# A change to a kernel

A Trainium2 kernel in raw Bass. Each change is traced through the code before it is run; then its result is given, and at the end why.

## The inputs

From the reference program:

~~~python
D_MODEL = 1024
BATCH = 1
SEQ = 256
DEPTH = 1
HEAD_DIM = 64
MOBA_HEADS = 8
SB_HEADS = 8
MOBA_WIDTH = MOBA_HEADS * HEAD_DIM
SB_WIDTH = SB_HEADS * HEAD_DIM
MOBA_BLOCK = 256
MOBA_TOPK = 3
MOBA_Q_CHUNK = 16
SB_Q_BLOCK = 128
MEM_TOKENS = 256
X_HEADS = 4
X_HEAD_DIM = 128
X_WIDTH = X_HEADS * X_HEAD_DIM
D_FF = 4 * D_MODEL
IN_COLS = 3 * MOBA_WIDTH + 3 * SB_WIDTH + 2 * D_MODEL
RMS_EPS = 1e-6
NEG = -1e30
kernel_name = "hybrid_moba_stickbreak_gated_block"
_drawn_inputs = setup_inputs
def setup_inputs(seed: int = 0) -> dict:
    key = jax.random.key(seed)
    ks = jax.random.split(key, 20)
    def w(k, shape, fan_in):
        return jax.random.normal(k, shape, jnp.float32) * (fan_in ** -0.5)
    def gain(k, shape):
        return 1.0 + 0.02 * jax.random.normal(k, shape, jnp.float32)
    L = DEPTH
    return {
        "x": jax.random.normal(ks[0], (BATCH, SEQ, D_MODEL), jnp.float32),
        "mem": jax.random.normal(ks[1], (BATCH, MEM_TOKENS, D_MODEL), jnp.float32),
        "g_mix": gain(ks[2], (L, D_MODEL)),
        "w_in": w(ks[3], (L, D_MODEL, IN_COLS), D_MODEL),
        "w_br_moba": w(ks[4], (L, MOBA_WIDTH, D_MODEL), MOBA_WIDTH),
        "w_br_sb": w(ks[5], (L, SB_WIDTH, D_MODEL), SB_WIDTH),
        "w_out": w(ks[6], (L, D_MODEL, D_MODEL), D_MODEL),
        "g_cross": gain(ks[7], (L, D_MODEL)),
        "g_mem": gain(ks[8], (L, D_MODEL)),
        "w_xq": w(ks[9], (L, D_MODEL, X_WIDTH), D_MODEL),
        "w_xkv": w(ks[10], (L, D_MODEL, 2 * X_WIDTH), D_MODEL),
        "w_xo": w(ks[11], (L, X_WIDTH, D_MODEL), X_WIDTH),
        "g_mlp": gain(ks[12], (L, D_MODEL)),
        "w_up": w(ks[13], (L, D_MODEL, D_FF), D_MODEL),
        "w_down": w(ks[14], (L, D_FF, D_MODEL), D_FF),
        "g_final": gain(ks[15], (D_MODEL,)),
    }
def setup_inputs(seed=0):
    import zlib
    import numpy as np
    out = dict(_drawn_inputs(seed))
    spreads = {}
    factors = {'g_mix': 5.273, 'g_cross': 8.0, 'g_mem': 8.0, 'g_mlp': 9.989, 'g_final': 8.056}
    for name, (base, spread) in spreads.items():
        noise = np.random.default_rng([zlib.crc32(name.encode()), seed]).standard_normal(out[name].shape)
        drawn = base * np.exp(spread * noise) if base else spread * noise
        out[name] = __import__('jax').numpy.asarray(drawn.astype(out[name].dtype))
    for name, factor in factors.items():
        out[name] = (out[name] * factor).astype(out[name].dtype)
    return out
~~~

## The kernel

This version passes the check below. Parts that the changes do not touch are left out, as marked.

~~~python
import concourse.bass as bass
from concourse import mybir
from contextlib import ExitStack
P = 128
def weight_chunks(width, xw, d, ff):
    qkv, at = 3 * width, {}
    cols = [("w_in", 0, 8, base + 256 * j, 256) for base in (0, qkv) for j in range(4)]
    cols += [("w_in", 4 * j, 4, base, 512) for base in (2 * width, qkv + 2 * width) for j in range(2)]
    at["gate"] = len(cols)
    cols += [("w_in", 0, 8, 2 * qkv + 256 * j, 256) for j in range(2 * d // 256)]
    mem_k = [("w_xkv", 0, 8, 256 * j, 256) for j in range(2)]
    mem_v = [("w_xkv", 4 * j, 4, xw, 512) for j in range(2)]
    at["mem_k0"] = len(cols)
    cols += [mem_k[0]]
    at["branch"] = len(cols)
    cols += [(w, 0, 4, 512 * n, 512) for n in range(2) for w in ("w_br_moba", "w_br_sb")]
    at["out"] = len(cols)
    cols += [("w_out", 2 * j, 2, 0, 1024) for j in range(4)]
    at["mem_k1"], at["mem_v0"], at["xq"], at["mem_v1"] = (len(cols) + j for j in (0, 1, 2, 4))
    cols += [mem_k[1], mem_v[0]] + [("w_xq", 0, 8, 256 * j, 256) for j in range(2)] + [mem_v[1]]
    at["xo"] = len(cols)
    cols += [("w_xo", 2 * j, 2, 0, 1024) for j in range(2)]
    at["up"] = len(cols)
    pairs = ff // 256
    up = [("w_up", 0, 8, 256 * i, 256) for i in range(pairs)]
    down = [("w_down", 2 * i, 2, 0, d) for i in range(pairs)]
    cols += [up[0]]
    for i in range(1, pairs):
        cols += [up[i], down[i - 1]]
    cols += [down[-1]]
    return cols, at
def hybrid_layer(nc, x, xT, mem, memT, gains, g_final, weights, ff, out):
    fp32, f32r = mybir.dt.float32, mybir.dt.float32r
    ACT, ALU = mybir.ActivationFunctionType, mybir.AluOpType
    AX = mybir.AxisListType.X
    SEQ, D = x.shape[1], x.shape[2]
    TOK = SEQ // P
    KT = D // P
    HEADS, DH = 8, 64
    WIDTH = HEADS * DH
    XH, XDH = 4, 128
    XW = XH * XDH
    RING, RAW = 4, 6
    CH = 2048
    PAIRS = ff // (2 * P)
    EPS, NEG = 1e-6, -1e30
    assert (SEQ, TOK, KT) == (256, 2, 8)
    chunks, at_chunk = weight_chunks(WIDTH, XW, D, ff)
    GATE0, BR0, OUT0, XQ0, XO0, UP0 = (at_chunk[n] for n in ("gate", "branch", "out", "xq", "xo", "up"))
    MK = [at_chunk["mem_k0"], at_chunk["mem_k1"]]
    MV = [at_chunk["mem_v0"], at_chunk["mem_v1"]]
    LOOP0 = UP0 + 3
    LAST = len(chunks) - 1
    BODY = 12
    PEEL = (LAST - LOOP0) % BODY
    LOOP0 += PEEL
    ITERS = (LAST - LOOP0) // BODY
    assert (BODY % RING, BODY % RAW, PEEL % 4) == (0, 0, 0) and LAST == UP0 + 2 * PAIRS - 1
    X_PIECES = [(0, 1), (1, 2), (2, 4), (4, 6), (6, 8)]
    PIECES = [(0, *p) for p in X_PIECES] + [(1, k, k + 2) for k in range(0, 8, 2)] + [(2, 0, 4), (2, 4, 8)]
    def piece_no(i):
        return sum(k1 < KT for _, _, k1 in PIECES[:i + 1])
    ctx = ExitStack()
    with ctx:
        at = [(nc.sbuf_base + 31) // 32 * 32]
        def place(name, shape, dt=fp32, over=None):
            size = 4
            for s in shape[1:]:
                size *= s
            offset = at[0] if over is None else over
            t = nc.alloc_sbuf_tensor_at(name, shape, dt, offset=offset)
            if over is None:
                at[0] += (size + 31) // 32 * 32
            return t, offset
        def sb(name, shape, dt=fp32, over=None):
            return place(name, shape, dt, over)[0]
        def sem(name):
            return ctx.enter_context(nc.semaphore(name))
        raw, o = place("raw", [P, RAW, CH])
        w_lo = sb("w_lo", [P, RAW, CH], f32r, over=o)
        w_hi = sb("w_hi", [P, RING, CH], f32r)
        res = sb("res", [P, TOK, D])
        hT_hi = sb("hT_hi", [P, KT, SEQ], f32r)
        hT_lo = sb("hT_lo", [P, KT, SEQ], f32r)
        mT_hi = sb("mT_hi", [P, KT, SEQ], f32r)
        mT_lo = sb("mT_lo", [P, KT, SEQ], f32r)
        qkT, o = place("qkT", [P, 16, SEQ])
        zeros = sb("zeros", [P, P], over=o)
        xT_raw = sb("xT_raw", [P, KT, SEQ], over=o + 8192)
        mixT_hi = sb("mixT_hi", [P, KT, SEQ], f32r, over=o)
        mixT_lo = sb("mixT_lo", [P, KT, SEQ], f32r, over=o + 8192)
        xqT = sb("xqT", [P, XH, SEQ], over=o)
        v_tok, o = place("v_tok", [P, TOK, 2 * WIDTH])
        mkT = sb("mkT", [P, XH, SEQ], over=o)
        mv_tok = sb("mv_tok", [P, TOK, XW], over=o + 4096)
        gfin = sb("gfin", [P, D], over=o)
        gateT, o = place("gateT", [P, 16, SEQ])
        xs = sb("xs", [P, TOK, D], over=o)
        memT_raw = sb("memT_raw", [P, KT, SEQ], over=o)
        mem_tok = sb("mem_tok", [P, TOK, D], over=o + 8192)
        aT_hi = sb("aT_hi", [P, 8, SEQ], f32r)
        aT_lo = sb("aT_lo", [P, 8, SEQ], f32r)
        alibi, o = place("alibi", [P, HEADS, SEQ])
        mo_u = sb("mo_u", [P, 2, 384])
        mo_pT = sb("mo_pT", [P, 2, 384])
        sb_aT = sb("sb_aT", [P, 2, 384])
        sb_t, o_t = place("sb_t", [P, 2, 384])
        sp_hi = sb("sp_hi", [P, 2, 384], f32r, over=o_t)
        sb_sp, o_sp = place("sb_sp", [P, 2, 384])
        sp_lo = sb("sp_lo", [P, 2, 384], f32r, over=o_sp)
        gated_a = sb("gated_a", [P, 2, 512], over=o)
        gated_b = sb("gated_b", [P, 2, 512], over=o + 4096)
        x_p = sb("x_p", [P, XH, 512], over=o)
        x_pT = sb("x_pT", [P, XH, 512], over=o + 8192)
        relu = sb("relu", [P, 2, 512], over=o)
        relu2 = sb("relu2", [P, 2, 512], over=o + 4096)
        ident = sb("ident", [P, P])
        neg_ones_r = sb("neg_ones_r", [P, P], f32r)
        neg_ones = neg_ones_r[:, :].bitcast(fp32)
        ident_r = sb("ident_r", [P, P], f32r)
        neg_tri_r = sb("neg_tri_r", [P, P], f32r)
        future_r = sb("future_r", [P, 2, P], f32r)
        gT = sb("gT", [P, 32])
        rstd_diag = sb("rstd_diag", [P, SEQ])
        rstd_row = sb("rstd_row", [P, 2, SEQ])
        mem_row = sb("mem_row", [P, 2, SEQ])
        half = sb("half", [P, 2])
        stat = sb("stat", [P, 5, 2])
        var = sb("var", [P, 5, 2])
        rstd = sb("rstd", [P, 5, 2])
        mo_max = sb("mo_max", [P, 4])
        mo_nmax = sb("mo_nmax", [P, 4])
        mo_sum = sb("mo_sum", [P, 4])
        mo_rsum = sb("mo_rsum", [P, 4])
        x3_ms = sb("x3_ms", [P, TOK, 2])
        x_scale = sb("x_scale", [P, 2])
        x_max = sb("x_max", [P, XH, 2])
        x_bias = sb("x_bias", [P, XH, 2])
        x_sum = sb("x_sum", [P, XH, 2])
        x_rsum = sb("x_rsum", [P, XH, 2])
        assert at[0] <= nc.sbuf_usable_end
        X, MEM, X1, X2, X3 = range(5)
        G_MIX, G_CROSS, G_MEM, G_MLP = range(0, 32, 8)
        banks = ctx.enter_context(nc.psum_tensor("bank", [P, 8, 512], fp32))
        bank = [banks[:, i, :] for i in range(8)]
        MO_S, MO_PT, SB_Z, ATT_O = (2, 3), (6, 3), (4, 5), 7
        WARM_UP = 8
        V_BANKS, MV_BANKS, X_S, X_PT = ((0, 1), (6, 7)), (5, 2), (0, 1, 3, 6), (7, 4, 3, 6)
        X_ROW_BANK, MEM_ROW_BANK = 7, 1
        x_in = [sem(f"x_in{t}") for t in range(TOK)]
        xT_in = [sem(f"xT_in{q}") for q in range(len(X_PIECES))]
        piece_in = [sem(f"piece_in{i}") for i in range(len(PIECES))]
        piece_hi, piece_lo = sem("piece_hi"), sem("piece_lo")
        diag_ready, row_done, row_ready = sem("diag_ready"), sem("row_done"), sem("row_ready")
        gains_in, memT_in, mem_in, gfin_in = sem("gains_in"), sem("memT_in"), sem("mem_in"), sem("gfin_in")
        raw_in = [sem(f"raw_in{s}") for s in range(RAW)]
        stored = sem("stored")
        ident_ready, masks_ready, alibi_ready = sem("ident_ready"), sem("masks_ready"), sem("alibi_ready")
        zeros_ready = sem("zeros_ready")
        pool_step, dve_step = sem("pool_step"), sem("dve_step")
        w_hi_ready, w_lo_ready, w_used = sem("w_hi_ready"), sem("w_lo_ready"), sem("w_used")
        half_ready, sumsq_act, sumsq_dve = sem("half_ready"), sem("sumsq_act"), sem("sumsq_dve")
        rstd_ready = sem("rstd_ready")
        NAMES = {X: "x", MEM: "mem", X1: "x1", X2: "x2"}
        transposed = {n: sem(f"{NAMES[n]}_transposed") for n in (X1, X2)}
        hi_done = {n: sem(f"{s}_hi_done") for n, s in NAMES.items()}
        lo_done = {n: sem(f"{s}_lo_done") for n, s in NAMES.items()}
        qk_evac, v_evac, gate_evac = sem("qk_evac"), sem("v_evac"), sem("gate_evac")
        mo_s, mo_biased, mo_exp, mo_normed = sem("mo_s"), sem("mo_biased"), sem("mo_exp"), sem("mo_normed")
        mo_t, mo_pt = sem("mo_t"), sem("mo_pt")
        sb_z, sb_abs, sb_e, sb_ln = sem("sb_z"), sem("sb_abs"), sem("sb_e"), sem("sb_ln")
# ... lines 172 to 179 left out
        x_t, x_pt, x_av, xo_hi, xo_lo = sem("x_t"), sem("x_pt"), sem("x_av"), sem("xo_hi"), sem("xo_lo")
        u_relu, u_sq, u_hi, u_lo = sem("u_relu"), sem("u_sq"), sem("u_hi"), sem("u_lo")
        tile_done, x3_ready, gained = sem("tile_done"), sem("x3_ready"), sem("gained")
        fin, fin_act = sem("fin"), sem("fin_act")
        block = ctx.enter_context(nc.Block())
        @block.sync
        def _(sp):
            def load(c, slot, used=None):
                if used is not None:
                    sp.wait_ge(w_used, used)
                sp.dma_start(raw[:, slot, :], weights[bass.ds(c, 1), :, :].rearrange("c p n -> (c p) n"))\
                    .then_inc(raw_in[slot], 16)
            def load_piece(i):
                c, k0, k1 = PIECES[i]
                cols = slice(k0 * 256, k1 * 256)
                sp.dma_start(raw[:, c, cols], weights[c, :, cols]).then_inc(raw_in[c] if k1 == KT else piece_in[i], 16)
            for q, (k0, k1) in enumerate(X_PIECES):
                sp.dma_start(xT_raw[:, k0:k1, :], xT[:, k0:k1, :]).then_inc(xT_in[q], 16)
                load_piece(q)
            for i in range(len(X_PIECES), len(PIECES)):
                load_piece(i)
            load(3, 3)
            for t in range(TOK):
                sp.dma_start(res[:, t, :], x[0, t * P:(t + 1) * P, :]).then_inc(x_in[t], 16)
            for c in range(4, LOOP0):
                load(c, c % RAW, c - RAW + 1 if c >= RAW else None)
                if c == 8:
                    sp.dma_start(mem_tok[:, :, :], mem[0, :, :].rearrange("(t p) d -> p t d", p=P)).then_inc(mem_in, 16)
                if c == 9:
                    sp.wait_ge(sumsq_act, 1)
                    sp.wait_ge(sumsq_dve, 1)
                    sp.dma_start(memT_raw[:, :, :], memT[:, :, :]).then_inc(memT_in, 16)
            with sp.Fori(0, ITERS) as i:
                for c in range(LOOP0, LOOP0 + BODY):
                    load(BODY * i + c, c % RAW, BODY * i + (c - RAW + 1))
            load(LAST, LAST % RAW, LAST - RAW + 1)
            sp.wait_ge(x_av, XH)
            sp.dma_start(gfin[:, :], g_final.rearrange("(a d) -> a d", a=1).to_broadcast([P, D])).then_inc(gfin_in, 16)
            for t in range(TOK):
                sp.wait_ge(fin, t + 1)
                if t == TOK - 1:
                    sp.wait_ge(fin_act, 1)
                sp.dma_start(out[0, t * P:(t + 1) * P, :], xs[:, t, :]).then_inc(stored, 16)
            sp.wait_ge(stored, 16 * TOK)
        @block.gpsimd
        def _(pool):
            steps = [0]
            def step(ins):
                steps[0] += 1
                ins.then_inc(pool_step, 1)
                pool.wait_ge(pool_step, steps[0])
            nc.gpsimd.memset(half[:, :], -0.5).then_inc(half_ready, 1)
            step(nc.gpsimd.memset(ident[:, :], 0.0))
            nc.gpsimd.affine_select(out=ident[:, :], in_=ident[:, :], compare_op=ALU.not_equal, fill=1.0, base=0,
                                    pattern=[[-1, P]], channel_multiplier=1).then_inc(ident_ready, 1)
            def rsqrt(n, t0=0, t1=TOK):
                step(nc.gpsimd.tensor_scalar(var[:, n, t0:t1], stat[:, n, t0:t1], 1.0 / D, EPS, ALU.mult, ALU.add))
                nc.gpsimd.tensor_tensor(rstd[:, n, t0:t1], var[:, n, t0:t1], half[:, t0:t1], ALU.pow)\
                    .then_inc(rstd_ready, 1)
            pool.wait_ge(half_ready, 1)
            pool.wait_ge(sumsq_act, 1)
            pool.wait_ge(sumsq_dve, 1)
            rsqrt(X)
            step(nc.gpsimd.memset(neg_ones, -1.0))
            nc.gpsimd.affine_select(out=neg_tri_r[:, :], in_=neg_ones, compare_op=ALU.is_ge, fill=0.0, base=0,
                                    pattern=[[-1, P]], channel_multiplier=1).then_inc(masks_ready, 1)
            step(nc.gpsimd.memset(future_r[:, :, :].bitcast(fp32), 0.0))
            step(nc.gpsimd.affine_select(out=future_r[:, :, :], in_=future_r[:, :, :].bitcast(fp32),
                                         compare_op=ALU.is_gt, fill=NEG, base=0, pattern=[[0, 2], [1, P]],
                                         channel_multiplier=-1))
            nc.gpsimd.tensor_copy(ident_r[:, :], ident[:, :]).then_inc(masks_ready, 1)
            step(nc.gpsimd.iota(alibi[:, 0, :], pattern=[[1, SEQ]], base=-P, channel_multiplier=-1,
                                allow_small_or_imprecise_dtypes=True))
            for h in range(HEADS - 1, -1, -1):
                step(nc.gpsimd.tensor_scalar(alibi[:, h, :], alibi[:, 0, :], 2.0 ** (-8.0 * (h + 1) / HEADS), 0.0,
                                             ALU.mult, ALU.add))
            for h in range(HEADS):
                last = nc.gpsimd.affine_select(out=alibi[:, h, :], in_=alibi[:, h, :], compare_op=ALU.is_ge, fill=NEG,
                                               base=P, pattern=[[-1, SEQ]], channel_multiplier=1)
                last.then_inc(alibi_ready, 1)
            pool.wait_ge(sumsq_dve, 2)
            rsqrt(MEM)
            pool.wait_ge(sumsq_dve, 3)
            rsqrt(X1)
            for t in range(TOK):
                pool.wait_ge(sumsq_act, 2 * t + 3)
                step(nc.gpsimd.tensor_scalar(var[:, X3, t:t + 1], x3_ms[:, t, 0:1], x3_ms[:, t, 1:2], EPS, ALU.add,
                                             ALU.add))
                nc.gpsimd.tensor_tensor(rstd[:, X3, t:t + 1], var[:, X3, t:t + 1], half[:, 0:1], ALU.pow)\
                    .then_inc(rstd_ready, 1)
        T_AT = {X1: [(b, m) for b in (0, 1, 6, 7) for m in range(2)],
                X2: [(0, 0), (1, 0), (7, 0), (4, 0), (2, 0), (2, 1), (3, 0), (3, 1)]}
        def t_tile(n, k):
            b, m = T_AT[n][k]
            return bank[b][:, SEQ * m:SEQ * m + SEQ]
        def bank_full(n, k):
            return 1 + max(j for j in range(KT) if T_AT[n][j][0] == T_AT[n][k][0])
        def flat(t):
            return t.rearrange("p b t -> p (b t)")
        @block.scalar
        def _(act):
            copy = nc.scalar.activation
            nc.scalar.preload_act_table_set("natural_log_exp_and_others")
            act.dma_start(gT[:, :], gains[:, :]).then_inc(gains_in, 16)
            def split_hi(slot, rslot, arrived, used):
                act.wait_ge(raw_in[rslot], arrived)
                if used is not None:
                    act.wait_ge(w_used, used)
                copy(w_hi[:, slot, :], raw[:, rslot, :], ACT.Copy).then_inc(w_hi_ready, 1)
            def split(c):
                split_hi(c % RING, c % RAW, 16 * (c // RAW + 1), c - RING + 1 if c >= RING else None)
            def high_T(n, k, dst, g):
                act.wait_ge(transposed[n], bank_full(n, k))
                copy(dst[:, k, :], t_tile(n, k), ACT.Copy, scale=gT[:, g + k:g + k + 1]).then_inc(hi_done[n], 1)
            def high_in(n, k, dst, whole, g):
                copy(dst[:, k, :], whole[:, k, :], ACT.Copy, scale=gT[:, g + k:g + k + 1])\
                    .then_inc(hi_done[n], 1)
            def split_piece(i):
                c, k0, k1 = PIECES[i]
                cols = slice(k0 * 256, k1 * 256)
                act.wait_ge(raw_in[c] if k1 == KT else piece_in[i], 16)
                copy(w_hi[:, c, cols], raw[:, c, cols], ACT.Copy)\
                    .then_inc(w_hi_ready if k1 == KT else piece_hi, 1)
            act.wait_ge(gains_in, 16)
            for q, (k0, k1) in enumerate(X_PIECES):
                act.wait_ge(xT_in[q], 16)
                for k in range(k0, k1):
                    high_in(X, k, hT_hi, xT_raw, G_MIX)
                split_piece(q)
            for i in range(len(X_PIECES), len(PIECES)):
                split_piece(i)
            split(3)
            act.wait_ge(x_in[0], 16)
            copy(xs[:, 0, :], res[:, 0, :], ACT.Square, accum_out=stat[:, X, 0:1]).then_inc(sumsq_act, 1)
            for c in range(4, 12):
                split(c)
            act.wait_ge(rstd_ready, 1)
            def v_out(b):
                act.wait_ge(w_used, 10 + 2 * b)
                for t in range(TOK):
                    copy(v_tok[:, t, b * WIDTH:(b + 1) * WIDTH], bank[V_BANKS[b][t]][:, :], ACT.Copy,
                         scale=rstd[:, X, t:t + 1]).then_inc(v_evac, 1)
            def att_high(p):
                act.wait_ge(sb_av, p + 1)
                copy(aT_hi[:, p:p + 5:4, :], bank[ATT_O].rearrange("p (b q) -> p b q", b=2), ACT.Copy)\
                    .then_inc(att_hi, 1)
            def softplus_exp(p):
                act.wait_ge(sb_z, p + 1)
                if p:
                    act.wait_ge(sb_c, p)
                copy(sb_t[:, :, :], banks[:, SB_Z[0]:SB_Z[1] + 1, 0:384], ACT.Abs).then_inc(sb_abs, 1)
                act.wait_ge(sb_abs, p + 1)
                copy(sb_t[:, :, :], sb_t[:, :, :], ACT.Exp, scale=-1.0).then_inc(sb_e, 1)
                act.wait_ge(sb_e, p + 1)
                copy(sb_t[:, :, :], sb_t[:, :, :], ACT.Ln, bias=1.0).then_inc(sb_ln, 1)
                act.wait_ge(mo_biased, p + 1)
                for i in range(2):
                    for q, (a, b) in enumerate(((0, 128), (128, 384))):
                        last = copy(mo_u[:, i, a:b], mo_u[:, i, a:b], ACT.Exp,
                                    bias=mo_nmax[:, 2 * i + q:2 * i + q + 1],
                                    accum_out=mo_sum[:, 2 * i + q:2 * i + q + 1])
                last.then_inc(mo_exp, 1)
                act.wait_ge(sb_raw, p + 1)
                copy(sp_hi[:, :, :], sb_sp[:, :, :], ACT.Copy).then_inc(sp_hi_done, 1)
            act.wait_ge(memT_in, 16)
            split(12)
            softplus_exp(0)
            v_out(0)
            split(13)
            for k in range(KT):
                high_in(MEM, k, mT_hi, memT_raw, G_MEM)
                if k == KT // 2:
                    split(14)
            v_out(1)
            split(15)
            for p in range(HEADS // 2):
                act.wait_ge(sb_c, p + 1)
                if p:
                    act.wait_ge(sb_av, p)
                copy(sb_aT[:, :, :], banks[:, SB_Z[0]:SB_Z[1] + 1, 0:384], ACT.Exp).then_inc(sb_exp, 1)
                split(GATE0 + 2 * p + 4)
                if p + 1 < HEADS // 2:
# ... lines 362 to 365 left out
            for n in range(2):
                for b in range(2):
                    s = gateT[:, 8 * b + 4 * n:8 * b + 4 * n + 4, :]
                    copy(s, s, ACT.Sigmoid).then_inc(sig_ready, 1)
                if n == 0:
                    split(24)
            for j in range(4):
                act.wait_ge(mixed, j + 1)
                copy(flat(mixT_hi[:, 2 * j:2 * j + 2, :]), gated_a[:, j % 2, :], ACT.Copy).then_inc(mix_hi, 1)
                if j == 1:
                    split(25)
# ... lines 377 to 383 left out
            for k in range(KT):
                high_T(X1, k, hT_hi, G_CROSS)
            split(32)
            split(33)
            for j in range(2):
                act.wait_ge(w_used, XQ0 + j + 1)
                copy(flat(xqT[:, 2 * j:2 * j + 2, :]), bank[(7, 4)[j]][:, :], ACT.Copy).then_inc(xq_evac, 1)
                if j == 0:
                    split(34)
            for h in range(XH):
                act.wait_ge(x_biased, h + 1)
                for t in range(TOK):
                    last = copy(x_p[:, h, SEQ * t:SEQ * t + SEQ], bank[X_S[h]][:, SEQ * t:SEQ * t + SEQ], ACT.Exp,
                                bias=x_bias[:, h, t:t + 1], scale=x_scale[:, t:t + 1],
                                accum_out=x_sum[:, h, t:t + 1])
# ... lines 399 to 401 left out
            for t in range(TOK):
                copy(mv_tok[:, t, :], bank[MV_BANKS[t]][:, :], ACT.Copy, scale=rstd[:, MEM, t:t + 1])\
                    .then_inc(mv_evac, 1)
            split(35)
            for p in range(2):
                act.wait_ge(x_av, 2 * p + 2)
                copy(flat(aT_hi[:, 2 * p:2 * p + 2, :]), bank[p][:, :], ACT.Copy).then_inc(xo_hi, 1)
            split(36)
            split(37)
            split(38)
            for k in range(KT):
                high_T(X2, k, hT_hi, G_MLP)
            split(39)
            def square_relu(b, used, relu_free, mine):
                act.wait_ge(w_used, used)
                if relu_free is not None:
                    act.wait_ge(u_sq, relu_free)
                copy(relu[:, b, :], bank[b][:, :], ACT.Relu).then_inc(u_relu, 1)
                act.wait_ge(u_relu, mine)
                copy(flat(aT_hi[:, 4 + 2 * b:6 + 2 * b, :]), relu[:, b, :], ACT.Square).then_inc(u_hi, 1)
            square_relu(0, UP0 + 1, None, 1)
            square_relu(1, UP0 + 2, None, 2)
            def mlp_steps(first, n, i=0):
                for c in range(first, first + n, 2):
                    for d in (c + 1, c + 2):
                        split_hi(d % RING, d % RAW, 16 * (BODY // RAW) * i + 16 * (d // RAW + 1),
                                 BODY * i + (d - RING + 1))
                    u = (c - UP0 + 1) // 2
                    square_relu(u % 2, BODY * i + (c + 1), BODY // 2 * i + (u - 1), BODY // 2 * i + (u + 1))
# ... lines 431 to 433 left out
            for t in range(TOK):
                for c in range(2):
                    act.wait_ge(x3_ready, 2 * t + c + 1)
                    copy((relu, relu2)[t][:, c, :], res[:, t, 512 * c:512 * c + 512], ACT.Square, scale=D ** -0.5,
                         accum_out=x3_ms[:, t, c:c + 1]).then_inc(sumsq_act, 1)
            act.wait_ge(gained, 4)
            act.wait_ge(rstd_ready, 5)
            copy(xs[:, 1, D // 2:D], xs[:, 1, D // 2:D], ACT.Copy, scale=rstd[:, X3, 1:2]).then_inc(fin_act, 1)
        @block.vector
        def _(dve):
            steps = [0]
            def step(ins):
                steps[0] += 1
                ins.then_inc(dve_step, 1)
                dve.wait_ge(dve_step, steps[0])
            sub = ALU.subtract
            def low(dst, whole, high):
                return nc.vector.tensor_tensor(dst, whole, high.bitcast(fp32), sub)
            def split_lo(slot, rslot, hi):
                dve.wait_ge(w_hi_ready, hi)
                low(w_lo[:, rslot, :], raw[:, rslot, :], w_hi[:, slot, :]).then_inc(w_lo_ready, 1)
            def split(c):
                split_lo(c % RING, c % RAW, c + 1)
            def low_T(n, k, hi, lo, g):
                dve.wait_ge(hi_done[n], bank_full(n, k))
                nc.vector.scalar_tensor_tensor(lo[:, k, :], t_tile(n, k), gT[:, g + k:g + k + 1],
                                               hi[:, k, :].bitcast(fp32), ALU.mult, sub).then_inc(lo_done[n], 1)
            def sum_squares(scratch, src, n, t):
                return nc.vector.tensor_tensor_reduce(out=scratch, in0=src, in1=src, scale=1.0, scalar=0.0,
                                                      op0=ALU.mult, op1=ALU.add, accum_out=stat[:, n, t:t + 1])
            def low_in(n, k, hi, lo, whole, g):
                dve.wait_ge(hi_done[n], k + 1)
                nc.vector.scalar_tensor_tensor(lo[:, k, :], whole[:, k, :], gT[:, g + k:g + k + 1],
                                               hi[:, k, :].bitcast(fp32), ALU.mult, sub).then_inc(lo_done[n], 1)
            def split_piece(i):
                c, k0, k1 = PIECES[i]
                cols = slice(k0 * 256, k1 * 256)
                dve.wait_ge(*((w_hi_ready, c + 1) if k1 == KT else (piece_hi, piece_no(i))))
                low(w_lo[:, c, cols], raw[:, c, cols], w_hi[:, c, cols])\
                    .then_inc(w_lo_ready if k1 == KT else piece_lo, 1)
            def diagonal(n, rows):
                dve.wait_ge(rstd_ready, rows)
                for t in range(TOK):
                    last = nc.vector.tensor_scalar(rstd_diag[:, t * P:(t + 1) * P], ident[:, :], rstd[:, n, t:t + 1],
                                                   -1.0, ALU.mult, ALU.mult)
                last.then_inc(diag_ready, 1)
            def spread(dst, b, rows):
                dve.wait_ge(row_done, rows)
                for j in range(2):
                    last = nc.vector.tensor_copy(dst[:, j, :], bank[b][:, 0:SEQ])
                last.then_inc(row_ready, 1)
            nc.vector.memset(zeros[:, :], 0.0).then_inc(zeros_ready, 1)
            dve.wait_ge(gains_in, 16)
            for q, (k0, k1) in enumerate(X_PIECES):
                for k in range(k0, k1):
                    low_in(X, k, hT_hi, hT_lo, xT_raw, G_MIX)
                split_piece(q)
            for i in range(len(X_PIECES), len(PIECES)):
                split_piece(i)
            split(3)
            dve.wait_ge(x_in[1], 16)
            sum_squares(xs[:, 1, :], res[:, 1, :], X, 1).then_inc(sumsq_dve, 1)
            dve.wait_ge(ident_ready, 1)
            diagonal(X, 1)
            split(4)
            spread(rstd_row, X_ROW_BANK, 1)
            dve.wait_ge(row_ready, 1)
            for c in range(8):
                dve.wait_ge(w_used, c + 1)
                nc.vector.scalar_tensor_tensor(flat(qkT[:, 2 * c:2 * c + 2, :]), bank[c][:, :],
                                               DH ** -0.5 if c % 4 < 2 else 1.0, flat(rstd_row[:, :, :]),
                                               ALU.mult, ALU.mult).then_inc(qk_evac, 1)
                split(c + 5)
            dve.wait_ge(mem_in, 16)
            for t in range(TOK):
                last = sum_squares(mem_tok[:, t, :], mem_tok[:, t, :], MEM, t)
            last.then_inc(sumsq_dve, 1)
            def att_low(p):
                dve.wait_ge(att_hi, p + 1)
                low(aT_lo[:, p:p + 5:4, :], bank[ATT_O].rearrange("p (b q) -> p b q", b=2), aT_hi[:, p:p + 5:4, :])\
                    .then_inc(att_lo, 1)
            def scores(p):
# ... lines 516 to 518 left out
                for i in range(2):
                    for q, (a, b, c) in enumerate(((0, 128, 128), (128, 384, 0))):
                        last = nc.vector.tensor_tensor_reduce(out=mo_u[:, i, a:b], in0=bank[MO_S[i]][:, a:b],
                                                              in1=alibi[:, 2 * p + i, c:SEQ], scale=1.0, scalar=-3e38,
# ... lines 523 to 531 left out
                for i in range(2):
                    for q, (a, b) in enumerate(((0, 128), (128, 384))):
                        last = nc.vector.tensor_scalar(mo_u[:, i, a:b], mo_u[:, i, a:b],
                                                       mo_rsum[:, 2 * i + q:2 * i + q + 1], None, ALU.mult)
                last.then_inc(mo_normed, 1)
                dve.wait_ge(sp_hi_done, p + 1)
                low(sp_lo[:, :, :], sb_sp[:, :, :], sp_hi[:, :, :]).then_inc(sp_lo_done, 1)
            dve.wait_ge(alibi_ready, HEADS)
            scores(0)
            diagonal(MEM, 2)
            split(13)
            for k in range(KT):
                low_in(MEM, k, mT_hi, mT_lo, memT_raw, G_MEM)
                if k == KT // 2:
                    split(14)
            split(15)
            spread(mem_row, MEM_ROW_BANK, 2)
            def gate_out(h):
                dve.wait_ge(w_used, GATE0 + h + 1)
                nc.vector.tensor_tensor(flat(gateT[:, 2 * h:2 * h + 2, :]), bank[h % 2][:, :],
                                        flat(rstd_row[:, :, :]), ALU.mult).then_inc(gate_evac, 1)
# ... lines 553 to 568 left out
            def mem_k_out(i, b):
                dve.wait_ge(row_ready, 2)
                dve.wait_ge(w_used, MK[i] + 1)
                nc.vector.tensor_tensor(flat(mkT[:, 2 * i:2 * i + 2, :]), bank[b][:, :], flat(mem_row[:, :, :]),
                                        ALU.mult).then_inc(mk_evac, 1)
            mem_k_out(0, 3)
            for j in range(4):
# ... lines 576 to 588 left out
                dve.wait_ge(mix_hi, j + 1)
                low(flat(mixT_lo[:, 2 * j:2 * j + 2, :]), gated_a[:, jj, :], flat(mixT_hi[:, 2 * j:2 * j + 2, :]))\
                    .then_inc(mix_lo, 1)
                if j == 1:
# ... lines 593 to 596 left out
            def wait_tile(t, c, n, used):
                i = 2 * t + c
                dve.wait_ge(*((tile_done, 3 * n + i + 1) if i < 3 else (w_used, used)))
            def add_residual(n, used, banks, done):
                for t in range(TOK):
                    for c in range(2):
                        wait_tile(t, c, n, used)
                        s = res[:, t, 512 * c:512 * c + 512]
                        last = nc.vector.tensor_tensor(s, bank[banks[2 * t + c]][:, :], s, ALU.add)
                    last.then_inc(done, 1)
# ... lines 607 to 609 left out
            for k in range(KT):
                low_T(X1, k, hT_hi, hT_lo, G_CROSS)
            split(32)
            dve.wait_ge(x1_ready, TOK)
# ... lines 614 to 619 left out
            for h in range(XH):
                dve.wait_ge(x_s, h + 1)
                step(nc.vector.tensor_reduce(x_max[:, h, :], bank[X_S[h]][:, :].rearrange("p (t k) -> p t k", t=TOK),
                                             axis=AX, op=ALU.max))
                nc.vector.scalar_tensor_tensor(x_bias[:, h, :], x_max[:, h, :], -1.0, x_scale[:, :], ALU.mult,
                                               ALU.mult).then_inc(x_biased, 1)
# ... lines 626 to 648 left out
            def square_low(b, n):
                dve.wait_ge(u_relu, n)
                nc.vector.tensor_tensor(relu2[:, b, :], relu[:, b, :], relu[:, b, :], ALU.mult).then_inc(u_sq, 1)
                dve.wait_ge(u_sq, n)
                dve.wait_ge(u_hi, n)
                low(flat(aT_lo[:, 4 + 2 * b:6 + 2 * b, :]), relu2[:, b, :], flat(aT_hi[:, 4 + 2 * b:6 + 2 * b, :]))\
                    .then_inc(u_lo, 1)
# ... lines 656 to 663 left out
            def mlp_steps(first, n, i=0):
                for c in range(first, first + n, 2):
                    for d in (c + 1, c + 2):
                        split_lo(d % RING, d % RAW, BODY * i + (d + 1))
                    u = (c - UP0 + 1) // 2
                    square_low(u % 2, BODY // 2 * i + (u + 1))
# ... lines 670 to 672 left out
            def x3(t, c):
                wait_tile(t, c, 2, LAST + 1)
                s = res[:, t, 512 * c:512 * c + 512]
                nc.vector.scalar_tensor_tensor(s, bank[(2, 3, 5, 6)[2 * t + c]][:, :], rstd[:, X2, t:t + 1], s,
                                               ALU.mult, ALU.add).then_inc(x3_ready, 1)
            def gain(t, c):
                s = slice(512 * c, 512 * c + 512)
                dve.wait_ge(x3_ready, TOK * t + c + 1)
                nc.vector.tensor_tensor(xs[:, t, s], res[:, t, s], gfin[:, s], ALU.mult).then_inc(gained, 1)
            def normed(t, cols):
                dve.wait_ge(gained, 2 * t + 2)
                dve.wait_ge(rstd_ready, 4 + t)
                nc.vector.tensor_scalar(xs[:, t, cols], xs[:, t, cols], rstd[:, X3, t:t + 1], None, ALU.mult)\
                    .then_inc(fin, 1)
            dve.wait_ge(gfin_in, 16)
            for t in range(TOK):
                for c in range(2):
# ... lines 690 to 695 left out
        def _(pe):
            mm, tr = nc.tensor.matmul, nc.tensor.transpose
            def weights_T(c, xh, xl, k0, nk, outs, used, kt_wait=None, between=None):
                cols = CH // nk
                if used is not None:
                    pe.wait_ge(w_lo_ready, used)
                order = [(k, m) for m in range(len(outs)) for k in range(nk)]
                if kt_wait:
# ... lines 704 to 715 left out
                last.then_inc(w_used, 1)
            def weights_move(chunk, xh, xl, k0, nk, outs, used, start, stop, tiles=False, between=None):
                cols = CH // nk
                wh, wl = w_hi[:, chunk % RING, :], w_lo[:, chunk % RAW, :]
                pe.wait_ge(w_lo_ready, used)
                for t in range(TOK):
                    for cs in ([[0], [1]] if tiles else [range(cols // 512)]):
# ... lines 723 to 733 left out
            def halves(b):
                return [bank[b][:, 0:SEQ], bank[b][:, SEQ:2 * SEQ]]
            def transpose_stream(n, src, ready):
                for t in range(TOK):
                    pe.wait_ge(ready, t + 1)
                    for k in range(KT):
                        last = tr(t_tile(n, k)[:, t * P:(t + 1) * P], src[:, t, k * P:(k + 1) * P], ident[:, :])
                        if t == TOK - 1:
                            last.then_inc(transposed[n], 1)
# ... lines 743 to 745 left out
            def pieces_of(c):
                def wait(k):
                    if c == 0:
                        pe.wait_ge(lo_done[X], k + 1)
                    for i, (chunk, k0, k1) in enumerate(PIECES):
                        if (chunk, k0) == (c, k):
                            pe.wait_ge(*((w_lo_ready, c + 1) if k1 == KT else (piece_lo, piece_no(i))))
                return wait
            def spread_rstd(b, n):
                pe.wait_ge(masks_ready, 1)
                pe.wait_ge(diag_ready, n)
                mm(bank[b][:, 0:SEQ], neg_ones, rstd_diag[:, :], start=True, stop=True).then_inc(row_done, 1)
# ... lines 758 to 797 left out
            def gate(h, m):
                c = GATE0 + h
                for kk in range(KT):
                    a = kk * 256 + m * P
                    wh, wl = w_hi[:, c % RING, a:a + P], w_lo[:, c % RAW, a:a + P]
                    for n, (w, v) in enumerate(((wh, hT_hi), (wh, hT_lo), (wl, hT_hi))):
                        last = mm(halves(h % 2)[m], w, v[:, kk, :], start=kk == 0 and n == 0,
                                  stop=kk == KT - 1 and n == 2)
                return last
            def attended(p):
                o = bank[ATT_O]
                for b, a_ in enumerate((mo_pT, sb_aT)):
                    if b == 1:
                        pe.wait_ge(sb_exp, p + 1)
                    for kt, (qa, qb, ka, kb) in enumerate(((0, 256, 0, 256), (128, 256, 256, 384))):
                        for i in range(2):
                            v0 = b * WIDTH + DH * (2 * p + i)
                            last = mm(o[DH * i:DH * i + DH, SEQ * b + qa:SEQ * b + qb], v_tok[:, kt, v0:v0 + DH],
                                      a_[:, i, ka:kb], start=b == 0 and kt == 0, stop=kt == 1, skip_group_check=True)
                last.then_inc(sb_av, 1)
            for p in range(HEADS // 2):
                if p == 0:
                    pe.wait_ge(v_evac, 2)
                    spread_rstd(MEM_ROW_BANK, 2)
                else:
                    pe.wait_ge(gate_evac, 2 * p - 1)
                pe.wait_ge(w_lo_ready, GATE0 + 2 * p + 1)
                gate(2 * p, 0)
                gate(2 * p, 1).then_inc(w_used, 1)
                pe.wait_ge(sp_lo_done, p + 1)
                for i in range(2):
                    z = bank[SB_Z[i]]
                    for sp in (sp_hi, sp_lo):
                        mm(z[:, 128:256], neg_ones_r[:, :], sp[:, i, 256:384], start=False, stop=False,
                           skip_group_check=True)
                    mm(z[:, 0:384], neg_tri_r[:, :], sp_hi[:, i, :], start=False, stop=False, skip_group_check=True)
# ... lines 834 to 842 left out
                t.then_inc(mo_t, 1)
                pe.wait_ge(*((gate_evac, 2 * p) if p else (row_ready, 2)))
                pe.wait_ge(w_lo_ready, GATE0 + 2 * p + 2)
                gate(2 * p + 1, 0)
                if p + 1 < HEADS // 2:
# ... lines 848 to 880 left out
            def cross_scores(p):
                pe.wait_ge(xq_evac, p + 1)
                for h in (2 * p, 2 * p + 1):
                    for t in range(TOK):
                        last = mm(bank[X_S[h]][:, SEQ * t:SEQ * t + SEQ], xqT[:, h, t * P:(t + 1) * P], mkT[:, h, :],
                                  start=True, stop=True)
                    last.then_inc(x_s, 1)
            weights_T(XQ0, hT_hi, hT_lo, 0, KT, halves(7), XQ0 + 1)
            weights_T(XQ0 + 1, hT_hi, hT_lo, 0, KT, halves(4), XQ0 + 2, None, lambda: cross_scores(0))
            weights_move(MV[1], mT_hi, mT_lo, 4, 4, mv_out, MV[1] + 1, False, True,
                         between=lambda: cross_scores(1))
# ... lines 892 to 911 left out
            def up(u, i=0, kt_wait=None):
                if u >= 2:
                    pe.wait_ge(u_relu, BODY // 2 * i + (u - 1))
                c = UP0 + max(2 * u - 1, 0)
                weights_T(c, hT_hi, hT_lo, 0, KT, halves(u % 2), BODY * i + (c + 1), kt_wait)
            def down(u, i=0, start=False, stop=False):
                pe.wait_ge(u_lo, BODY // 2 * i + (u + 1))
                c = min(UP0 + 2 * u + 2, LAST)
                weights_move(c, aT_hi, aT_lo, 4 + 2 * (u % 2), 2, acc, BODY * i + (c + 1), start, stop, tiles=stop)
# ... lines 921 to 928 left out
                for u in range(first, first + BODY // 2):
                    up(u, i)
                    down(u - 1, i)
            down(PAIRS - 1, stop=True)
def kernel(**inputs):
    import numpy as np
    import concourse.bacc as bacc
    from concourse.bass_utils import run_bass_kernel_spmd
    def transposed(a):
        return a[0].T.reshape(-1, P, a.shape[1]).transpose(1, 0, 2)
    ff, width, xw = inputs["w_up"].shape[2], inputs["w_br_moba"].shape[1], inputs["w_xq"].shape[2]
    chunks, _ = weight_chunks(width, xw, inputs["x"].shape[2], ff)
    weights = np.stack([inputs[w][0, k0 * P:(k0 + nk) * P, c0:c0 + nc_].reshape(nk, P, nc_).transpose(1, 0, 2)
                        .reshape(P, nk * nc_) for w, k0, nk, c0, nc_ in chunks])
    gains = np.concatenate([inputs[g][0].reshape(-1, P).T for g in ("g_mix", "g_cross", "g_mem", "g_mlp")], axis=1)
    laid_out = {"x": inputs["x"], "xT": transposed(inputs["x"]), "mem": inputs["mem"],
                "memT": transposed(inputs["mem"]), "gains": gains, "g_final": inputs["g_final"], "weights": weights}
    nc = bacc.Bacc("TRN2", target_bir_lowering=False, num_devices=1)
    arrays, args = {}, []
    for name, a in laid_out.items():
        a = np.ascontiguousarray(a)
        arrays[f"in_{name}_dram"] = a
        args.append(nc.dram_tensor(f"in_{name}_dram", a.shape, mybir.dt.from_np(a.dtype), kind="ExternalInput").ap())
    shape = inputs["x"].shape
    out = nc.dram_tensor("out_dram", shape, mybir.dt.float32, kind="ExternalOutput").ap()
    hybrid_layer(nc, *args, ff, out)
    return run_bass_kernel_spmd(nc, [arrays], core_ids=[0]).results[0]["out_dram"]
~~~

## The check

Each version is built for the chip and then run in the instruction-level simulator with its race detector on. The run must end, and the outputs must be finite and agree with the reference within bounds. A version can fail by a data race, a semaphore race, a deadlock, NaN or inf, wrong values, a read of memory that it has not written, or a refusal by the build. The simulator fills memory that was never written with NaN and refuses most reads of bytes that still belong to an earlier tile. The race detector takes semaphore waits and drains, with what follows from them, as order. Queue order serves between TensorE's matmuls and transposes, except in the row-tile case below; on another engine it does not order a compute instruction's write after an earlier compute instruction's read, whatever the distance. It also counts as data races, when nothing orders them, two engines on one PSUM bank and 32-partition quadrant, reads included; two matmuls from different row tiles of one tiling mode into one bank and quadrant; and two Pool instructions in which different Q7 cores both read or both write the same 16 partitions, the cores being counted from each operand's start partition. A wait on an engine's compute instruction covers its earlier compute instructions. Most reads of SBUF or PSUM bytes last written under another tensor's name are refused, padding included.

## Change 1, to the kernel above

~~~diff
--- before.py
+++ after.py
@@ -29,7 +29,7 @@
         cols += [up[i], down[i - 1]]
     cols += [down[-1]]
     return cols, at
-def hybrid_layer(nc, x, xT, mem, memT, gains, g_final, weights, ff, out):
+def hybrid_layer(nc, x, head0, head, chunk1, chunk2, mem, memT, g_final, weights, ff, out):
     fp32, f32r = mybir.dt.float32, mybir.dt.float32r
     ACT, ALU = mybir.ActivationFunctionType, mybir.AluOpType
     AX = mybir.AxisListType.X
@@ -56,8 +56,8 @@
     LOOP0 += PEEL
     ITERS = (LAST - LOOP0) // BODY
     assert (BODY % RING, BODY % RAW, PEEL % 4) == (0, 0, 0) and LAST == UP0 + 2 * PAIRS - 1
-    X_PIECES = [(0, 1), (1, 2), (2, 4), (4, 6), (6, 8)]
-    PIECES = [(0, *p) for p in X_PIECES] + [(1, k, k + 2) for k in range(0, 8, 2)] + [(2, 0, 4), (2, 4, 8)]
+    GAINS = 32
+    PIECES = [(0, k, k + 1) for k in range(KT)] + [(1, k, k + 2) for k in range(0, 8, 2)] + [(2, 0, 4), (2, 4, 8)]
     def piece_no(i):
         return sum(k1 < KT for _, _, k1 in PIECES[:i + 1])
     ctx = ExitStack()
@@ -84,13 +84,18 @@
         hT_lo = sb("hT_lo", [P, KT, SEQ], f32r)
         mT_hi = sb("mT_hi", [P, KT, SEQ], f32r)
         mT_lo = sb("mT_lo", [P, KT, SEQ], f32r)
+        gains_room, o_gains = place("gains_room", [P, GAINS])
         qkT, o = place("qkT", [P, 16, SEQ])
-        zeros = sb("zeros", [P, P], over=o)
-        xT_raw = sb("xT_raw", [P, KT, SEQ], over=o + 8192)
+        assert o == o_gains + 4 * GAINS
+        head_all = sb("head_all", [P, GAINS + KT * 2 * SEQ], over=o_gains)
+        gT = head_all[:, 0:GAINS]
+        head_raw = head_all[:, GAINS:GAINS + KT * 2 * SEQ].rearrange("p (k n) -> p k n", k=KT)
+        xT_raw, w0_raw = head_raw[:, :, 0:SEQ], head_raw[:, :, SEQ:2 * SEQ]
         mixT_hi = sb("mixT_hi", [P, KT, SEQ], f32r, over=o)
         mixT_lo = sb("mixT_lo", [P, KT, SEQ], f32r, over=o + 8192)
         xqT = sb("xqT", [P, XH, SEQ], over=o)
         v_tok, o = place("v_tok", [P, TOK, 2 * WIDTH])
+        zeros = sb("zeros", [P, P], over=o)
         mkT = sb("mkT", [P, XH, SEQ], over=o)
         mv_tok = sb("mv_tok", [P, TOK, XW], over=o + 4096)
         gfin = sb("gfin", [P, D], over=o)
@@ -120,7 +125,6 @@
         ident_r = sb("ident_r", [P, P], f32r)
         neg_tri_r = sb("neg_tri_r", [P, P], f32r)
         future_r = sb("future_r", [P, 2, P], f32r)
-        gT = sb("gT", [P, 32])
         rstd_diag = sb("rstd_diag", [P, SEQ])
         rstd_row = sb("rstd_row", [P, 2, SEQ])
         mem_row = sb("mem_row", [P, 2, SEQ])
@@ -148,12 +152,12 @@
         V_BANKS, MV_BANKS, X_S, X_PT = ((0, 1), (6, 7)), (5, 2), (0, 1, 3, 6), (7, 4, 3, 6)
         X_ROW_BANK, MEM_ROW_BANK = 7, 1
         x_in = [sem(f"x_in{t}") for t in range(TOK)]
-        xT_in = [sem(f"xT_in{q}") for q in range(len(X_PIECES))]
+        raw_in = [sem(f"raw_in{s}") for s in range(RAW)]
+        head_arrived = [sem(f"head_arrived{k}") for k in range(KT - 1)] + [raw_in[0]]
         piece_in = [sem(f"piece_in{i}") for i in range(len(PIECES))]
         piece_hi, piece_lo = sem("piece_hi"), sem("piece_lo")
         diag_ready, row_done, row_ready = sem("diag_ready"), sem("row_done"), sem("row_ready")
-        gains_in, memT_in, mem_in, gfin_in = sem("gains_in"), sem("memT_in"), sem("mem_in"), sem("gfin_in")
-        raw_in = [sem(f"raw_in{s}") for s in range(RAW)]
+        memT_in, mem_in, gfin_in = sem("memT_in"), sem("mem_in"), sem("gfin_in")
         stored = sem("stored")
         ident_ready, masks_ready, alibi_ready = sem("ident_ready"), sem("masks_ready"), sem("alibi_ready")
         zeros_ready = sem("zeros_ready")
@@ -192,11 +196,12 @@
             def load_piece(i):
                 c, k0, k1 = PIECES[i]
                 cols = slice(k0 * 256, k1 * 256)
-                sp.dma_start(raw[:, c, cols], weights[c, :, cols]).then_inc(raw_in[c] if k1 == KT else piece_in[i], 16)
-            for q, (k0, k1) in enumerate(X_PIECES):
-                sp.dma_start(xT_raw[:, k0:k1, :], xT[:, k0:k1, :]).then_inc(xT_in[q], 16)
-                load_piece(q)
-            for i in range(len(X_PIECES), len(PIECES)):
+                src = (chunk1, chunk2)[c - 1][k0 // (k1 - k0)]
+                sp.dma_start(raw[:, c, cols], src).then_inc(raw_in[c] if k1 == KT else piece_in[i], 16)
+            sp.dma_start(head_all[:, 0:GAINS + 2 * SEQ], head0).then_inc(head_arrived[0], 16)
+            for k in range(1, KT):
+                sp.dma_start(head_raw[:, k, :], head[k - 1]).then_inc(head_arrived[k], 16)
+            for i in range(KT, len(PIECES)):
                 load_piece(i)
             load(3, 3)
             for t in range(TOK):
@@ -280,7 +285,6 @@
         def _(act):
             copy = nc.scalar.activation
             nc.scalar.preload_act_table_set("natural_log_exp_and_others")
-            act.dma_start(gT[:, :], gains[:, :]).then_inc(gains_in, 16)
             def split_hi(slot, rslot, arrived, used):
                 act.wait_ge(raw_in[rslot], arrived)
                 if used is not None:
@@ -300,13 +304,12 @@
                 act.wait_ge(raw_in[c] if k1 == KT else piece_in[i], 16)
                 copy(w_hi[:, c, cols], raw[:, c, cols], ACT.Copy)\
                     .then_inc(w_hi_ready if k1 == KT else piece_hi, 1)
-            act.wait_ge(gains_in, 16)
-            for q, (k0, k1) in enumerate(X_PIECES):
-                act.wait_ge(xT_in[q], 16)
-                for k in range(k0, k1):
-                    high_in(X, k, hT_hi, xT_raw, G_MIX)
-                split_piece(q)
-            for i in range(len(X_PIECES), len(PIECES)):
+            for k in range(KT):
+                act.wait_ge(head_arrived[k], 16)
+                high_in(X, k, hT_hi, xT_raw, G_MIX)
+                copy(w_hi[:, 0, k * SEQ:k * SEQ + SEQ], w0_raw[:, k, :], ACT.Copy)\
+                    .then_inc(w_hi_ready if k == KT - 1 else piece_hi, 1)
+            for i in range(KT, len(PIECES)):
                 split_piece(i)
             split(3)
             act.wait_ge(x_in[0], 16)
@@ -483,12 +486,13 @@
                     last = nc.vector.tensor_copy(dst[:, j, :], bank[b][:, 0:SEQ])
                 last.then_inc(row_ready, 1)
             nc.vector.memset(zeros[:, :], 0.0).then_inc(zeros_ready, 1)
-            dve.wait_ge(gains_in, 16)
-            for q, (k0, k1) in enumerate(X_PIECES):
-                for k in range(k0, k1):
-                    low_in(X, k, hT_hi, hT_lo, xT_raw, G_MIX)
-                split_piece(q)
-            for i in range(len(X_PIECES), len(PIECES)):
+            for k in range(KT):
+                dve.wait_ge(head_arrived[k], 16)
+                low_in(X, k, hT_hi, hT_lo, xT_raw, G_MIX)
+                dve.wait_ge(*((w_hi_ready, 1) if k == KT - 1 else (piece_hi, k + 1)))
+                low(w_lo[:, 0, k * SEQ:k * SEQ + SEQ], w0_raw[:, k, :], w_hi[:, 0, k * SEQ:k * SEQ + SEQ])\
+                    .then_inc(w_lo_ready if k == KT - 1 else piece_lo, 1)
+            for i in range(KT, len(PIECES)):
                 split_piece(i)
             split(3)
             dve.wait_ge(x_in[1], 16)
@@ -941,8 +945,11 @@
     weights = np.stack([inputs[w][0, k0 * P:(k0 + nk) * P, c0:c0 + nc_].reshape(nk, P, nc_).transpose(1, 0, 2)
                         .reshape(P, nk * nc_) for w, k0, nk, c0, nc_ in chunks])
     gains = np.concatenate([inputs[g][0].reshape(-1, P).T for g in ("g_mix", "g_cross", "g_mem", "g_mlp")], axis=1)
-    laid_out = {"x": inputs["x"], "xT": transposed(inputs["x"]), "mem": inputs["mem"],
-                "memT": transposed(inputs["mem"]), "gains": gains, "g_final": inputs["g_final"], "weights": weights}
+    head = np.concatenate([transposed(inputs["x"]), weights[0].reshape(P, 8, -1)], axis=2).transpose(1, 0, 2)
+    laid_out = {"x": inputs["x"], "head0": np.concatenate([gains, head[0]], axis=1), "head": head[1:],
+                "chunk1": weights[1].reshape(P, 4, -1).transpose(1, 0, 2),
+                "chunk2": weights[2].reshape(P, 2, -1).transpose(1, 0, 2), "mem": inputs["mem"],
+                "memT": transposed(inputs["mem"]), "g_final": inputs["g_final"], "weights": weights}
     nc = bacc.Bacc("TRN2", target_bir_lowering=False, num_devices=1)
     arrays, args = {}, []
     for name, a in laid_out.items():
~~~

### Trace

1. Hunks in order.
- Signature: `xT`, `gains` go; `head0`, `head`, `chunk1`, `chunk2` come.
- `PIECES`: chunk 0 becomes eight one-k pieces; `GAINS = 32`.
- SBUF: `gains_room` is placed before `qkT`; `head_all` lies over both; `gT`, `xT_raw`, `w0_raw` become views of it; `zeros` moves from `qkT` to `v_tok`.
- The separate `gT` is removed.
- Semaphores: `head_arrived[0..6]` new, `head_arrived[7]` is `raw_in[0]`; `xT_in`, `gains_in` go.
- Sync: `head0`, seven `head` DMAs, pieces of chunks 1 and 2 from new sources.
- ScalarE: the gains DMA goes; the chunk 0 high part is read from `w0_raw`.
- VectorE: the chunk 0 low part is read from `w0_raw`.
- Host: new layouts.

2. Layout in bytes per partition, with g = `o_gains`. `gains_room` takes 128 bytes, a multiple of 32, so `qkT` starts at g+128 and the assert holds. `head_all` has 32 + 8·512 = 4128 floats, 16512 bytes: 128 plus the 16384 of `qkT`, ending exactly at `v_tok`. The old `gT` also took 128 bytes, so the total is unchanged. `gT` occupies g..g+127, below `qkT`, `mixT_hi` and `xqT`; it is written and read only as `head_all`, so the late reads with `G_CROSS` and `G_MLP` find the name that wrote them.

3. Host data. `transposed(x)` is [128, 8, 256]; `weights[0]` is [128, 2048] ordered k then column, reshaped to [128, 8, 256]. Concatenated and transposed: [8, 128, 512], row k = xT k-tile then weight k-tile, matching `xT_raw` (0:256) and `w0_raw` (256:512). `head0` is [128, 544] against `head_all[:, 0:544]`; `head[k - 1]` is host row k. `chunk1` is [4, 128, 512]: piece (1,2,4) gives index 2//2 = 1, columns 512:1024, and (1,6,8) gives index 3, columns 1536:2048. `chunk2` is [2, 128, 1024]: (2,4,8) gives index 1, columns 1024:2048. The `laid_out` order x, head0, head, chunk1, chunk2, mem, memT, g_final, weights equals the signature. All DMAs are fp32 to fp32 with contiguous rows on the Sync queue.

4. Does `raw_in[0]` keep its count? The `head[6]` DMA adds 16, where piece (0,6,8) did before. Chunk 6 adds the next 16, and `split(6)` waits for 16·(6//6+1) = 32. Chunk 6 is issued after `w_used >= 1`, which follows TensorE's wait on `w_lo_ready >= 1`, which follows both engines' `wait_ge(head_arrived[7], 16)`. The second increment is therefore ordered after the waits for 16. Each other `head_arrived[k]` has one DMA and one value.

5. Piece counts. ScalarE raises `piece_hi` for k = 0..6 (values 1..7) and `w_hi_ready` at k = 7. `piece_no(i)` is i+1 for i = 0..6; VectorE waits `(piece_hi, k + 1)`, the same numbers. Then i = 8, 9, 10 give 8, 9, 10; i = 11 is (1,6,8), `w_hi_ready` 2; i = 12 gives 11; i = 13 `w_hi_ready` 3; `split(3)` waits for 4. ScalarE's increments come in that order. `piece_lo` mirrors it, and `pieces_of(0)` waits `lo_done[X] >= k+1` and `piece_lo >= k+1` (k = 7: `w_lo_ready >= 1`). Every wait names the increment it needs.

6. Removed waits. `gains_in` is replaced by `head_arrived[0]` on both engines, since `head0` carries the gains; it comes before the first `high_in` and `low_in`. `xT_in` on ScalarE becomes `head_arrived[k]`. VectorE's read of `w0_raw[:, k, :]` follows its own `head_arrived[k]` wait and the `piece_hi` wait for `w_hi` (k = 7: `w_hi_ready`).

7. Slot 0 of `raw`/`w_lo`. For chunk 0 it is now written only by VectorE as `w_lo[:, 0, ...]`, all eight column blocks, and read by TensorE as `w_lo`; nothing printed reads `raw[:, 0]` until chunk 6 has landed. The chunk 6 DMA overwrites it after `w_used >= 1`, behind TensorE's reads and VectorE's writes. The matmul loop of `weights_T` is partly left out. Operands: `w0_raw[:, k, :]` is an fp32 SBUF slice, 128 partitions from 0, unit step, legal for both engines.

8. Does the write of `qkT` overtake reads of `head_all`? `qkT[:, 2c:2c+2, :]` is 2048 bytes at g+128+2048c, exactly `head_raw[:, c, :]`. Before the change c = 0 covered only `zeros`; now c = 0 covers k-tile 0, c = 3 k-tile 3, c = 7 k-tile 7. The c = 0 write follows `dve.wait_ge(w_used, 1)`.
- ScalarE readers: its last one, the k = 7 copy, raises `w_hi_ready` to 1, and VectorE waited on that; a wait on a compute instruction covers earlier compute instructions of that engine.
- VectorE's own readers: queue order does not count for write after read. `dve.wait_ge(row_ready, 1)` stands directly before the loop and waits on VectorE's own `spread` copy, issued after all `low_in` and `low` reads, so it covers them. The chain `w_lo_ready >= 1` to `w_used >= 1` gives the same order a second time.
- The DMA writes were waited for through `head_arrived`.
All later reads of those bytes are as `qkT`, after all eight blocks are written under it.

9. Does `zeros` collide with `v_tok`? It covers the first 512 bytes, part of `v_tok[:, 0, 0:512]`, first written by `v_out(0)` after `act.wait_ge(w_used, 10)`. The memset is VectorE's first instruction, covered through `lo_done`, TensorE and `w_used`. The reader of `zeros` is left out. Its only signal is `zeros_ready`, and in the passing code its bytes were overwritten by the `qkT` write behind `w_used >= 1` and `row_ready >= 1`, so any read of it was ordered before that point. VectorE's later `split(c + 5)` increments lead to TensorE's `w_used >= 10`, so that point precedes `v_out(0)`. `v_tok` is then fully rewritten under its own name for both t and b before `attended` reads it. No DMA touches these bytes early; `gfin` arrives after `x_av`.

10. Does `zeros` leaving `qkT` matter for `head0`? Had it stayed, the memset would race the `head0` DMA; at `v_tok` it is outside g..g+16511.

11. Semaphore number and deadlock. `xT_in` (5) and `gains_in` (1) go; `head_arrived` adds 7 and `piece_in` grows from 11 to 14: four more. The Trainium skill's page "Trainium Kernel Development and Optimization" gives 256 per core; the printed names come to roughly 75 plus eight unprinted lines, far below that. The head DMAs wait on nothing; ScalarE's loop waits only on DMAs; VectorE waits on ScalarE and DMAs; no cycle is added.

12. Forecast. No fault is found in the printed lines. The riskiest new access is VectorE's `qkT` write over `w0_raw` and `xT_raw`, closed by `dve.wait_ge(row_ready, 1)` and `dve.wait_ge(w_used, c + 1)`. Next is `zeros` under `v_tok`, closed by `act.wait_ge(w_used, 10 + 2 * b)`. The version should pass.

Verdict before the run: it passes the check (chance of passing: 86 in 100).

### Result

The version passed the check. It also gave the right result on a Trainium2 chip.

## Why change 1 passed

A near version read memory that it had not written, or went out of bounds:

~~~text
RuntimeError: Attempt to read data for sbuf tensor head_raw_60 (id: 17) accessed memory that's potentially conflicting with
  - head_in0_59 (line 71, 
~~~

From that version to this one:

~~~diff
--- before.py
+++ after.py
@@ -85,9 +85,10 @@
         mT_hi = sb("mT_hi", [P, KT, SEQ], f32r)
         mT_lo = sb("mT_lo", [P, KT, SEQ], f32r)
-        gT, o_gains = place("gT", [P, GAINS])
+        gains_room, o_gains = place("gains_room", [P, GAINS])
         qkT, o = place("qkT", [P, 16, SEQ])
         assert o == o_gains + 4 * GAINS
-        head_in0 = sb("head_in0", [P, GAINS + 2 * SEQ], over=o_gains)
-        head_raw = sb("head_raw", [P, KT, 2 * SEQ], over=o)
+        head_all = sb("head_all", [P, GAINS + KT * 2 * SEQ], over=o_gains)
+        gT = head_all[:, 0:GAINS]
+        head_raw = head_all[:, GAINS:GAINS + KT * 2 * SEQ].rearrange("p (k n) -> p k n", k=KT)
         xT_raw, w0_raw = head_raw[:, :, 0:SEQ], head_raw[:, :, SEQ:2 * SEQ]
         mixT_hi = sb("mixT_hi", [P, KT, SEQ], f32r, over=o)
@@ -198,5 +199,5 @@
                 src = (chunk1, chunk2)[c - 1][k0 // (k1 - k0)]
                 sp.dma_start(raw[:, c, cols], src).then_inc(raw_in[c] if k1 == KT else piece_in[i], 16)
-            sp.dma_start(head_in0[:, :], head0).then_inc(head_arrived[0], 16)
+            sp.dma_start(head_all[:, 0:GAINS + 2 * SEQ], head0).then_inc(head_arrived[0], 16)
             for k in range(1, KT):
                 sp.dma_start(head_raw[:, k, :], head[k - 1]).then_inc(head_arrived[k], 16)
~~~

The exposed place is the first head DMA. `head0` is [128, 544] floats: 32 gains, then k-tile 0 of `xT` and of weight chunk 0. One transfer writes 2176 bytes per partition that are afterwards read through three views, `gT`, `xT_raw[:, 0, :]` and `w0_raw[:, 0, :]`. The deciding rule is the check's: most reads of SBUF or PSUM bytes last written under another tensor's name are refused.

The near version wrote those bytes with `sp.dma_start(head_in0[:, :], head0)` and read them through `head_raw`, a separate tensor placed with `over=o`. Its message names that pair: a read of `head_raw_60` conflicting with `head_in0_59`. The instruction is not printed; it is likely ScalarE's `high_in(X, k, hT_hi, xT_raw, G_MIX)` at k = 0. The separately placed `gT` overlapped `head_in0` too; the message stops before showing whether it would be refused (not run).

The passing version has one tensor, `head_all = sb("head_all", [P, GAINS + KT * 2 * SEQ], over=o_gains)`, 4128 floats, and takes `gT` and `head_raw` as slices of it. The DMA into `head_all[:, 0:GAINS + 2 * SEQ]` and every reader share one name. Both versions address the same bytes behind the same `head_arrived[0]` wait, so the near version's refusal concerns names; no chip run of it is shown.

The trace in hindsight. Two statements are false, and neither changes the verdict. Step 8 says that all later reads of the overwritten bytes are as `qkT`; `mixT_hi`, `mixT_lo` and `xqT` lie on them too and are later written and read under their own names. Step 11 puts the printed semaphores at roughly 75; they come to 88, still far below 256. Steps 1 and 2 decided it: step 1 records `gT`, `xT_raw` and `w0_raw` as views of `head_all`, and step 2 gives its 16512 bytes. Step 2 spelled out the name match only for `gT`; the near version failed on `head_raw`, for whose slices `xT_raw` and `w0_raw` step 1 recorded the view without testing the names, and step 12 ranked the `qkT` overwrite first. Step 9 rested on the left-out reader of `zeros`, step 7 on the left-out loop of `weights_T`, step 11 on an estimate of the unprinted semaphores. The pass settles these three for the check.

To carry over. When one DMA in raw Bass is made to fill bytes that several overlaid SBUF tensors read, check that the DMA's destination and each first reader are slices of the same allocated tensor, since the check refuses most reads under a name other than the last writer's.
